# A change to a kernel

A Trainium2 kernel in raw Bass for eight cores. Each change is traced through the code before it is run; then its result is given, and at the end why.

## The inputs

From the reference program:

~~~python
D_MODEL = 2048
BATCH = 8
SEQ = 2048
DEPTH = 1
GRID_W = 64
CTX_LEN = 256
HEAD_DIM = 128
N_HEADS = 8
N_KV_HEADS = 2
Q_PER_KV = N_HEADS // N_KV_HEADS
ATTN_W = N_HEADS * HEAD_DIM
KV_W = N_KV_HEADS * HEAD_DIM
POOL_WINDOWS = (2, 4, 8, 16)
N_POOL_GROUPS = len(POOL_WINDOWS)
POOL_W = D_MODEL // 2
POOL_GROUP_W = POOL_W // N_POOL_GROUPS
MIX_W = POOL_W + ATTN_W
PROJ_W = POOL_W + ATTN_W + 2 * KV_W
D_FF = ((8 * D_MODEL // 3 + 255) // 256) * 256
ROPE_THETA = 10000.0
AXIS_ROT = HEAD_DIM // 2
Q_BLOCK = 128
EPS = 1e-6
N_MOD = 6
kernel_name = "hybrid_pool_gqa_dit_block"
def setup_inputs(seed: int = 0) -> dict:
    key = jax.random.key(seed)
    ks = jax.random.split(key, 18)
    f32 = jnp.float32
    def nrm(k, shape, fan_in, mult=1.0):
        return jax.random.normal(k, shape, f32) * (mult * fan_in ** -0.5)
    return {
        "x": jax.random.normal(ks[0], (BATCH, SEQ, D_MODEL), f32),
        "c": jax.random.normal(ks[1], (BATCH, D_MODEL), f32),
        "ctx": jax.random.normal(ks[2], (BATCH, CTX_LEN, D_MODEL), f32),
        "c_ctx": jax.random.normal(ks[3], (D_MODEL,), f32),
        "w_ada": nrm(ks[4], (DEPTH, D_MODEL, N_MOD * D_MODEL), D_MODEL, 0.5),
        "b_ada": 0.02 * jax.random.normal(ks[5], (DEPTH, N_MOD * D_MODEL), f32),
        "norm_mix": 1.0 + 0.05 * jax.random.normal(ks[6], (DEPTH, D_MODEL), f32),
        "norm_ffn": 1.0 + 0.05 * jax.random.normal(ks[7], (DEPTH, D_MODEL), f32),
        "w_in": nrm(ks[8], (DEPTH, D_MODEL, PROJ_W), D_MODEL),
        "pool_w": nrm(ks[9], (DEPTH, N_POOL_GROUPS, POOL_GROUP_W, POOL_GROUP_W), POOL_GROUP_W),
        "pool_scale": 1.0 + 0.1 * jax.random.normal(ks[10], (DEPTH, POOL_W), f32),
        "q_norm": 1.0 + 0.05 * jax.random.normal(ks[11], (DEPTH, HEAD_DIM), f32),
        "k_norm": 1.0 + 0.05 * jax.random.normal(ks[12], (DEPTH, HEAD_DIM), f32),
        "w_out": nrm(ks[13], (DEPTH, MIX_W, D_MODEL), MIX_W),
        "w_gate": nrm(ks[14], (DEPTH, D_MODEL, D_FF), D_MODEL),
        "w_up": nrm(ks[15], (DEPTH, D_MODEL, D_FF), D_MODEL),
        "w_down": nrm(ks[16], (DEPTH, D_FF, D_MODEL), D_FF),
        "final_norm": 1.0 + 0.05 * jax.random.normal(ks[17], (D_MODEL,), f32),
    }
~~~

## The kernel

This version passes the check below. Parts that the changes do not touch are left out, as marked.

~~~python
import contextlib
import math
import numpy as np
import concourse.bass as bass
import concourse.mybir as mybir
from concourse.bass_utils import run_bass_kernel_spmd
F32 = mybir.dt.float32
BF16 = mybir.dt.bfloat16
AF = mybir.ActivationFunctionType
ALU = mybir.AluOpType
AX = mybir.AxisListType
T = 2048
D = 2048
NT = 16
CTX = 256
DFF = 5632
NF = 44
EPS = 1e-6
POOL_WINDOWS = (2, 4, 8, 16)
ENGS = ("pe", "act", "dve", "pool", "sp")
DEBUG_STOP = None
class Sched:
    def __init__(self):
        self.prog = {e: [] for e in ENGS}
        self.cnt = {}
        self.lastw = {}
        self.readers = {}
        self.seen = {e: {} for e in ENGS}
        self.bg_groups = set()
    def _collect(self, reads, writes):
        toks = {}
        def add(k, v):
            if toks.get(k, 0) < v:
                toks[k] = v
# ... lines 35 to 45 left out
    def _emit_waits(self, eng, toks, skip_self):
        for k in sorted(toks):
            v = toks[k]
            if k == eng and skip_self:
                continue
            if self.seen[eng].get(k, 0) >= v:
                continue
            self.seen[eng][k] = v
            self.prog[eng].append(("wait", k, v))
    def _record(self, tok, reads, writes):
        k, v = tok
        for r in reads:
            d = self.readers.setdefault(r, {})
            if d.get(k, 0) < v:
                d[k] = v
        for w in writes:
            self.lastw[w] = tok
            self.readers[w] = {}
    def op(self, eng, fns, reads=(), writes=(), wars=()):
        if callable(fns):
            fns = [fns]
        toks = self._collect(reads, tuple(writes) + tuple(wars))
        self._emit_waits(eng, toks, skip_self=(eng == "pe"))
        self.cnt[eng] = self.cnt.get(eng, 0) + 1
        tok = (eng, self.cnt[eng])
        self.prog[eng].append(("op", fns, eng, 1))
        self._record(tok, reads, writes)
        return tok
    def dma(self, queue, out, in_, group, reads=(), writes=(), background=False):
        if group not in self.cnt:
            self.cnt[group] = 0
            if background:
                self.bg_groups.add(group)
        toks = self._collect(reads, writes)
        if self.cnt[group] > 0 and toks.get(group, 0) < self.cnt[group]:
            toks[group] = self.cnt[group]
        self._emit_waits(queue, toks, skip_self=False)
        self.cnt[group] += 16
        tok = (group, self.cnt[group])
        self.prog[queue].append(("op", [lambda e, o=out, i=in_: e.dma_start(out=o, in_=i)], group, 16))
        self._record(tok, reads, writes)
        return tok
    def barrier(self):
        toks = {k: v for k, v in self.cnt.items() if v > 0 and k not in self.bg_groups}
        for e in ENGS:
            self._emit_waits(e, dict(toks), skip_self=(e == "pe"))
        self.lastw = {r: t for r, t in self.lastw.items() if t[0] in self.bg_groups}
        self.readers = {}
    def final_wait(self, eng, groups):
        toks = {g: self.cnt[g] for g in groups if self.cnt.get(g, 0) > 0}
        self._emit_waits(eng, toks, skip_self=False)
    def generate(self, nc):
        keys = [k for k, v in self.cnt.items() if v > 0]
        with contextlib.ExitStack() as st:
            sems = {k: st.enter_context(nc.semaphore("s_" + str(k))) for k in keys}
            block = st.enter_context(nc.Block())
            def run(engname):
                def body(e):
                    for item in self.prog[engname]:
                        if item[0] == "wait":
                            e.wait_ge(sems[item[1]], item[2])
                        else:
                            _, fns, semk, inc = item
                            ins = None
                            for f in fns:
                                ins = f(e)
                            ins.then_inc(sems[semk], inc)
                return body
            block.tensor(run("pe"))
            block.scalar(run("act"))
            block.vector(run("dve"))
            block.gpsimd(run("pool"))
            block.sync(run("sp"))
def build_program(debug_stop=None):
    nc = bass.Bass("TRN2", target_bir_lowering=False)
    def din(name, shape):
        return nc.dram_tensor(name, list(shape), F32, kind="ExternalInput").ap()
    x_d = din("x", [T, D])
# ... lines 124 to 126 left out
    vecs_d = din("vecs", [128, 40])
    gq_d = din("gq", [128])
    gk_d = din("gk", [128])
    fn_d = din("fn", [D])
    win_d = din("win", [5, 128, 16, 512])
    pw_d = din("pw", [128, 4, 2, 256])
    wo_d = din("wo", [8, 128, 4096])
    wgu_d = din("wgu", [NF, 128, 4096])
    wd_d = din("wd", [24, 128, 4096])
    cmat_d = din("cmat", [128, 22, 128])
    rope_d = din("rope", [128, 2, 16, 64])
    pfix_d = din("pfix", [128, 4, 2, 8])
    out_d = nc.dram_tensor("out", [T, D], F32, kind="ExternalOutput").ap()
    wo_s = nc.dram_tensor("wo_s", [8, 128, 4096], BF16, kind="Internal").ap()
    wgu_s = nc.dram_tensor("wgu_s", [NF, 128, 4096], BF16, kind="Internal").ap()
    wd_s = nc.dram_tensor("wd_s", [24, 128, 4096], BF16, kind="Internal").ap()
    dbg = {}
    if debug_stop is not None:
        dbg["qT"] = nc.dram_tensor("dbg_qT", [128, 8, T], BF16, kind="ExternalOutput").ap()
        dbg["kT"] = nc.dram_tensor("dbg_kT", [128, 2, T + CTX], BF16, kind="ExternalOutput").ap()
        dbg["V"] = nc.dram_tensor("dbg_V", [128, 18, 256], BF16, kind="ExternalOutput").ap()
        dbg["U"] = nc.dram_tensor("dbg_U", [128, 16, 1024], BF16, kind="ExternalOutput").ap()
        dbg["CP"] = nc.dram_tensor("dbg_CP", [128, 8, T], BF16, kind="ExternalOutput").ap()
        dbg["GB"] = nc.dram_tensor("dbg_GB", [128, 3, D], F32, kind="ExternalOutput").ap()
        dbg["mod"] = nc.dram_tensor("dbg_mod", [128, 64, 2], F32, kind="ExternalOutput").ap()
    s = Sched()
    with contextlib.ExitStack() as st:
        ARENA_W = 53200
        arena = st.enter_context(nc.sbuf_tensor("arena", [128, ARENA_W], F32))
        P = [st.enter_context(nc.psum_tensor("ps%d" % i, [128, 1024], F32)) for i in range(4)]
        def view(off, shape, dt):
            esz = 4 if dt == F32 else 2
            n = 1
            for d_ in shape[1:]:
                n *= d_
            nb = n * esz
            assert off % 4 == 0 and nb % 4 == 0 and off + nb <= ARENA_W * 4, (off, shape)
            a = arena[:, off // 4:(off + nb) // 4]
            if dt != F32:
                a = a.bitcast(dt)
            if len(shape) == 3:
                a = a.rearrange("p (a b) -> p a b", a=shape[1])
            elif len(shape) == 4:
                a = a.rearrange("p (a b c) -> p a b c", a=shape[1], b=shape[2])
            return a
        def bank(b):
            return P[b // 2][:, (b % 2) * 512:(b % 2) * 512 + 512]
        def bank_bf(b, n):
            return bank(b).bitcast(BF16)[:, 0:n * 128].rearrange("p (a b) -> p a b", a=n)
        O_QT = 0
        O_CP = 32768
        O_GB = 65536
        O_SM = 90112
        O_OV = 93696
        QT = view(O_QT, [128, 8, T], BF16)
        CP = view(O_CP, [128, 8, T], BF16)
        GB = view(O_GB, [128, 3, D], F32)
        o = O_SM
        ident = view(o, [128, 128], BF16); o += 256
        ones = view(o, [128, 128], BF16); o += 256
        vecs = view(o, [128, 40], F32); o += 160
        ABv = view(o, [128, 3, 16], F32); o += 192
        modsb = view(o, [128, 64, 2], F32); o += 512
# ... lines 190 to 192 left out
        stat = view(o, [128, 64], F32); o += 256
        pfix = view(o, [128, 4, 2, 8], F32); o += 256
        assert o <= O_OV
        def cat_chunk(j):
            return CP[:, j, :] if j < 8 else QT[:, j - 8, :]
        o = O_OV
        U = view(o, [128, 16, 1024], BF16); o += 32768
        kT = view(o, [128, 2, T + CTX], BF16); o += 9216
        V = view(o, [128, 18, 256], BF16); o += 9216
# ... lines 202 to 210 left out
        QTMP = 5120
        def mk_qtmp(b0):
            return dict(qr=view(b0, [128, 512], BF16), t1=view(b0 + 1024, [128, 4, 64], F32), junk=view(b0 + 1024, [128, 512], F32),
                        t2=view(b0 + 2048, [128, 4, 64], F32), qf=view(b0 + 3072, [128, 512], F32))
# ... lines 215 to 220 left out
        E = [view(o + i * 2048, [128, 1024], BF16) for i in range(3)]; o += 6144
# ... lines 222 to 229 left out
        x1 = view(o, [128, 4, D], F32); o += 32768
        actT = view(o, [128, NF, 512], BF16); o += 45056
        ring = [view(o + i * 8192, [128, 4096], BF16) for i in range(3)]; o += 24576
        xn3 = [view(o + i * 4096, [128, D], BF16) for i in range(2)]; o += 8192
        sg = [view(o + i * 2048, [128, 512], F32) for i in range(2)]; o += 4096
        tmp3 = [view(o + i * 2048, [128, 512], F32) for i in range(2)]; o += 4096
        assert o <= ARENA_W * 4, o
        s.dma("sp", cc, cc_d, "g_sm", writes=["cc"])
        s.dma("sp", vecs, vecs_d, "g_sm", writes=["vecs"])
        s.dma("sp", gqk[:, 0, :], gq_d.partition_broadcast(128), "g_sm", writes=["gq"])
        s.dma("sp", gqk[:, 1, :], gk_d.partition_broadcast(128), "g_sm", writes=["gk"])
        s.dma("sp", rope, rope_d, "g_sm", writes=["rope"])
        s.dma("sp", pfix, pfix_d, "g_sm", writes=["pfix"])
        s.op("act", lambda e: e.activation(out=sc2[:, :, 0], in_=cc[:, 0, :], func=AF.Silu), reads=["cc"], writes=["sc2a"])
        s.op("act", lambda e: e.activation(out=sc2[:, :, 1], in_=cc[:, 1, :], func=AF.Silu), reads=["cc"], writes=["sc2b"])
        s.op("dve", lambda e: e.tensor_copy(out=scbc, in_=sc2[:, :, 0:1].to_broadcast([128, 16, 128])), reads=["sc2a"], writes=["scbc"])
        s.op("dve", lambda e: e.tensor_scalar(out=gqk[:, 0, :], in0=gqk[:, 0, :], scalar1=1.0 / math.sqrt(128.0), scalar2=0.0, op0=ALU.mult, op1=ALU.add),
             reads=["gq"], writes=["gq"])
        pc_list = []
        for kind, src, dst, n in (("wo", wo_d, wo_s, 8), ("wgu", wgu_d, wgu_s, NF), ("wd", wd_d, wd_s, 24)):
            for c in range(n // 4):
                pc_list.append((kind, c, src, dst))
        pc_state = {"i": 0}
        def precast(k=1):
            for _ in range(k):
                i = pc_state["i"]
                if i >= len(pc_list):
                    return
                kind, c, src, dst = pc_list[i]
                s.dma("pool", dst[4 * c:4 * c + 4].rearrange("a p f -> (a p) f"), src[4 * c:4 * c + 4].rearrange("a p f -> (a p) f"),
                      "g_pc%d" % (i % 3), writes=[("scr", kind, c)], background=True)
                pc_state["i"] += 1
        MODBANK = 6
        GBANK = 7
        modps = bank(MODBANK)[:, 0:128].rearrange("p (a b) -> p a b", b=2)
        def wada_chunk(ch, slot, slotkey):
            part = ch // 4
            if part in (2, 5):
                gi = 0 if part == 2 else 1
                cols = slice((ch % 4) * 512, (ch % 4) * 512 + 512)
                fns = [lambda e, kc=kc: e.matmul(bank(GBANK), lhsT=scbc[:, kc, :], rhs=slot[:, kc, :], start=(kc == 0), stop=False) for kc in range(16)]
# ... lines 271 to 332 left out
        def stage_a_all(srcs, hb, a_idx, b_col):
            sl_next = stage_a1(srcs[0])
            for k in range(len(srcs)):
                sl_cur = sl_next
                if k + 1 < len(srcs):
                    sl_next = stage_a1(srcs[k + 1])
                stage_a2(sl_cur, hb, k * 128, a_idx, b_col)
        def inproj_group(slot, slotkey, hb, col0):
            b = 2 + cnt["grp"] % 6
            cnt["grp"] += 1
            sub = col0 // 128
            s.op("pe", [lambda e, kc=kc: e.matmul(bank(b), lhsT=hxB[hb][:, kc, col0:col0 + 128], rhs=slot[:, kc, :], start=(kc == 0), stop=(kc == 15)) for kc in range(16)],
                 reads=[slotkey] + [("hx", hb, sub, kc) for kc in range(16)], writes=[("ps", b)])
            return b
        def qk_post(b, nh, gidx, use_rope, tglob, dst_ap, qi, vdst=None):
            q = qtmp[qi]
            K = lambda name: (name, qi)
            W = nh * 128
# ... lines 351 to 403 left out
        def run_interleaved(gens, until=None):
            active = list(gens)
            while active:
                for g_ in list(active):
                    try:
                        r_ = next(g_)
                        if until is not None and r_ == until:
                            active.remove(g_)
                    except StopIteration:
                        active.remove(g_)
# ... lines 414 to 416 left out
        slot, skey = wring[it % 2], ("wr", it % 2)
        gl = []
        for cs in range(2):
# ... lines 420 to 424 left out
        for m in range(4):
            hb = m % 2
            a2_todo = None
            for n in range(5):
# ... lines 429 to 465 left out
                if n == 4:
                    precast(1)
        run_interleaved(pending)
        s.barrier()
        if debug_stop == 1:
            s.dma("sp", dbg["qT"], QT, "g_dbg", reads=[])
            s.dma("sp", dbg["kT"], kT, "g_dbg")
            s.dma("sp", dbg["V"], V, "g_dbg")
            s.dma("sp", dbg["U"], U, "g_dbg")
            s.dma("sp", dbg["mod"], modsb, "g_dbg")
            s.final_wait("sp", ["g_dbg"])
            s.generate(nc)
            return nc
# ... lines 479 to 482 left out
        def ring2_load():
            i = r2["next"]
            if i >= len(ring2_items):
                return
            s.dma("pool", wring2[i % 2], wada_d[ring2_items[i]], "g_r2_%d" % (i % 2), writes=[("wr2", i % 2)])
            r2["next"] += 1
        ring2_load()
        ring2_load()
        precast(1)
        pb_i = {"i": 0}
        def next_pbank():
            b = pb_i["i"] % 6
            pb_i["i"] += 1
            return b
        for g in range(4):
            w = POOL_WINDOWS[g]
            for i in range(4):
# ... lines 500 to 525 left out
                for dc in range(2):
                    b = next_pbank()
                    s.op("pe", [lambda e, b=b, kc=kc, dc=dc, g=g, psl=psl: e.matmul(bank(b), lhsT=poolw[:, g, kc, dc * 128:(dc + 1) * 128], rhs=pooled[psl][:, kc, :],
                                                                                    start=(kc == 0), stop=(kc == 1)) for kc in range(2)],
                         reads=["poolw", ("pooled", psl, 0), ("pooled", psl, 1)], writes=[("ps", b)])
                    s.op("act", lambda e, b=b, g=g, dc=dc, i=i: e.activation(out=CP[:, g * 2 + dc, i * 512:(i + 1) * 512], in_=bank(b), func=AF.Copy,
                                                                             scale=vecs[:, 32 + g * 2 + dc:33 + g * 2 + dc]),
                         reads=[("ps", b), "vecs"], writes=[("CP", i)])
            precast(1)
        steps = []
        for g in range(2):
            for i in range(4):
                for hh in range(4):
                    for pr in range(9):
                        steps.append((g, i, 4 * g + hh, pr))
        OB, DB = 4, 5
        def emit_qk(si):
            g, i, h, pr = steps[si]
            pp = si % 2
            s.op("pe", [lambda e, c=c, g=g, h=h, i=i, pp=pp, pr=pr: e.matmul(P[pp][:, c * 512:(c + 1) * 512], lhsT=kT[:, g, (2 * pr + c) * 128:(2 * pr + c + 1) * 128],
                                                                                rhs=QT[:, h, i * 512:(i + 1) * 512], start=True, stop=True) for c in range(2)],
                 reads=[("q", h, i)], writes=[("ps", 2 * pp), ("ps", 2 * pp + 1)])
            es = si % 3
            s.op("act", lambda e, pp=pp, es=es: e.activation(out=E[es], in_=P[pp][:], func=AF.Exp), reads=[("ps", 2 * pp), ("ps", 2 * pp + 1)], writes=[("E", es)])
# ... lines 550 to 566 left out
        def wada_rest_step():
            i = wch["i"]
            if i >= 16:
                return
            wada_chunk(8 + i, wring2[i % 2], ("wr2", i % 2))
            ring2_load()
            wch["i"] += 1
        emit_qk(0)
        for si in range(len(steps)):
            if si + 1 < len(steps):
                emit_qk(si + 1)
            emit_pv(si)
            if steps[si][3] == 8:
                itn = si // 9
                if itn % 2 == 1:
                    wada_rest_step()
                if itn % 4 == 3:
                    precast(1)
        while wch["i"] < 16:
            wada_rest_step()
        s.op("dve", lambda e: e.scalar_tensor_tensor(out=ABv[:, 2, :], in0=modsb[:, 48:64, 0], scalar=1.0, in1=vecs[:, 16:32], op0=ALU.add, op1=ALU.mult),
             reads=["modsb", "vecs"], writes=["AB2"])
        s.barrier()
        if debug_stop == 2:
            s.dma("sp", dbg["qT"], QT, "g_dbg")
            s.dma("sp", dbg["CP"], CP, "g_dbg")
            s.dma("sp", dbg["GB"], GB, "g_dbg")
            s.dma("sp", dbg["mod"], modsb, "g_dbg")
            s.final_wait("sp", ["g_dbg"])
            s.generate(nc)
            return nc
        items3 = []
        for i in range(4):
            items3 += [("wo", k, wo_s) for k in range(8)] + [("wgu", k, wgu_s) for k in range(NF)] + [("wd", k, wd_s) for k in range(24)]
        r3 = {"next": 0, "cons": 0}
        def ring3_load():
            i = r3["next"]
            if i >= len(items3):
                return
            kind, k, src = items3[i]
            s.dma("sp", ring[i % 3], src[k], "g_r3_%d" % (i % 3), reads=[("scr", kind, k // 4)], writes=[("r3", i % 3)])
            r3["next"] += 1
        def ring3_take():
            i = r3["cons"]
            r3["cons"] += 1
            return ring[i % 3], ("r3", i % 3)
        ssp = stat[:, 40:56].rearrange("p (a b) -> p a b", a=4)
        def evac_residual(bset, n, gidx, tcount):
            for sq_ in range(4):
                tb = tmp3[tcount["i"] % 2]
                tk = ("tmp3", tcount["i"] % 2)
                jb = sg[tcount["i"] % 2]
                jk = ("sg", tcount["i"] % 2)
                tcount["i"] += 1
                ncols = slice(n * 512, (n + 1) * 512)
                s.op("dve", lambda e, tb=tb, b=bset + sq_, ncols=ncols: e.tensor_tensor(out=tb, in0=bank(b), in1=GB[:, gidx, ncols], op=ALU.mult),
                     reads=[("ps", bset + sq_)], writes=[tk])
                s.op("dve", lambda e, tb=tb, sq_=sq_, ncols=ncols: e.tensor_tensor(out=x1[:, sq_, ncols], in0=tb, in1=x1[:, sq_, ncols], op=ALU.add),
                     reads=[tk, ("x1", sq_)], writes=[("x1", sq_)])
                s.op("act", lambda e, jb=jb, sq_=sq_, ncols=ncols, n=n: e.activation(out=jb, in_=x1[:, sq_, ncols], func=AF.Square, accum_out=ssp[:, sq_, n:n + 1]),
                     reads=[("x1", sq_)], writes=[jk, ("ssp", sq_, n)])
        def rstd_from_partials(sq_):
            ss = stat[:, 16 + sq_:17 + sq_]
            rs = stat[:, 20 + sq_:21 + sq_]
            s.op("dve", lambda e: e.tensor_reduce(out=ss, in_=ssp[:, sq_, :], axis=AX.X, op=ALU.add), reads=[("ssp", sq_, n_) for n_ in range(4)], writes=[("ss3", sq_)])
            s.op("act", lambda e: e.activation(out=ss, in_=ss, func=AF.Sqrt, scale=1.0 / D, bias=EPS), reads=[("ss3", sq_)], writes=[("ss3", sq_)])
            s.op("dve", lambda e: e.reciprocal(out=rs, in_=ss), reads=[("ss3", sq_)], writes=[("rs3", sq_)])
            return rs
        for _ in range(3):
            ring3_load()
        tcount = {"i": 0}
        for i in range(4):
            c0 = i * 512
            for q_ in range(4):
                s.dma("pool", x1[:, q_, :], x_d[c0 + q_ * 128:c0 + (q_ + 1) * 128, :], "g_x3%d" % (q_ % 2), writes=[("x1", q_)])
            if i == 0:
                precast(3)
            for n in range(4):
                bset = 0 if n % 2 == 0 else 4
                for kh in range(2):
                    slot, skey = ring3_take()
                    w3 = slot.rearrange("p (k c) -> p k c", k=8)
                    for sq_ in range(4):
                        s.op("pe", [lambda e, kc=kc, sq_=sq_, kh=kh, bset=bset, w3=w3, c0=c0: e.matmul(bank(bset + sq_), lhsT=cat_chunk(kh * 8 + kc)[:, c0 + sq_ * 128:c0 + (sq_ + 1) * 128],
                                                                                               rhs=w3[:, kc, :], start=(kh == 0 and kc == 0), stop=(kh == 1 and kc == 7))
                                    for kc in range(8)],
                             reads=[skey, ("cat", i)], writes=[("ps", bset + sq_)])
                    ring3_load()
                evac_residual(bset, n, 0, tcount)
            if i == 0:
                precast(3)
            rss = [rstd_from_partials(sq_) for sq_ in range(4)]
            def hf_a1(sq_):
                xb = sq_ % 2
                s.op("act", lambda e, sq_=sq_, xb=xb: e.activation(out=xn3[xb], in_=x1[:, sq_, :], func=AF.Copy, scale=rss[sq_]),
                     reads=[("x1", sq_), ("rs3", sq_)], writes=[("xn3", xb)])
            def hf_a2(sq_, c0=c0, i=i):
                xb = sq_ % 2
                pr = sq_ % 2
                trp = P[pr][:].bitcast(BF16).rearrange("p (j t) -> p j t", j=16)
                s.op("pe", [lambda e, j=j, trp=trp, xb=xb: e.transpose(out=trp[:, j, :], in_=xn3[xb][:, j * 128:(j + 1) * 128], identity=ident) for j in range(16)],
                     reads=[("xn3", xb), "ident"], writes=[("ps", 2 * pr), ("ps", 2 * pr + 1)])
                for j in range(16):
                    s.op("dve", lambda e, j=j, trp=trp, sq_=sq_, c0=c0: e.tensor_scalar(out=cat_chunk(j)[:, c0 + sq_ * 128:c0 + (sq_ + 1) * 128], in0=trp[:, j, :],
                                                                                        scalar1=ABv[:, 2, j:j + 1], scalar2=modsb[:, 32 + j, 0:1], op0=ALU.mult, op1=ALU.add),
                         reads=[("ps", 2 * pr + j // 8), "AB2", "modsb"], writes=[("hf", sq_, j)], wars=[("cat", i)])
            hf_a1(0)
            for sq_ in range(4):
                if sq_ + 1 < 4:
                    hf_a1(sq_ + 1)
                hf_a2(sq_)
            for f in range(NF):
                slot, skey = ring3_take()
                w4 = slot.rearrange("p (g k c) -> p g k c", g=2, k=16)
                gb_, ub_ = 2 * (f % 4), 2 * (f % 4) + 1
                s.op("pe", [lambda e, kc=kc, w4=w4, gb_=gb_, c0=c0: e.matmul(bank(gb_), lhsT=w4[:, 0, kc, :], rhs=cat_chunk(kc)[:, c0:c0 + 512], start=(kc == 0), stop=(kc == 15)) for kc in range(16)]
                     + [lambda e, kc=kc, w4=w4, ub_=ub_, c0=c0: e.matmul(bank(ub_), lhsT=w4[:, 1, kc, :], rhs=cat_chunk(kc)[:, c0:c0 + 512], start=(kc == 0), stop=(kc == 15)) for kc in range(16)],
                     reads=[skey] + [("hf", q_, kc) for q_ in range(4) for kc in range(16)], writes=[("ps", gb_), ("ps", ub_)])
                ring3_load()
                sgb = sg[f % 2]
                s.op("act", lambda e, sgb=sgb, gb_=gb_: e.activation(out=sgb, in_=bank(gb_), func=AF.Silu), reads=[("ps", gb_)], writes=[("sg", f % 2)])
                s.op("dve", lambda e, sgb=sgb, ub_=ub_, f=f: e.tensor_tensor(out=actT[:, f, :], in0=bank(ub_), in1=sgb, op=ALU.mult),
                     reads=[("ps", ub_), ("sg", f % 2)], writes=[("act", f)])
            for n in range(4):
                bset = 0 if n % 2 == 0 else 4
                for j in range(6):
                    slot, skey = ring3_take()
                    w3 = slot.rearrange("p (k c) -> p k c", k=8)
                    nfl = 8 if j < 5 else 4
                    for sq_ in range(4):
                        s.op("pe", [lambda e, fl=fl, j=j, sq_=sq_, bset=bset, w3=w3: e.matmul(bank(bset + sq_), lhsT=actT[:, 8 * j + fl, sq_ * 128:(sq_ + 1) * 128], rhs=w3[:, fl, :],
                                                                                             start=(j == 0 and fl == 0), stop=(8 * j + fl == NF - 1)) for fl in range(nfl)],
                             reads=[skey] + [("act", 8 * j + fl) for fl in range(nfl)], writes=[("ps", bset + sq_)])
                    ring3_load()
                evac_residual(bset, n, 1, tcount)
            for sq_ in range(4):
                rs = rstd_from_partials(sq_)
                s.op("dve", lambda e, sq_=sq_, rs=rs: e.scalar_tensor_tensor(out=x1[:, sq_, :], in0=x1[:, sq_, :], scalar=rs, in1=GB[:, 2, :], op0=ALU.mult, op1=ALU.mult),
                     reads=[("x1", sq_), ("rs3", sq_)], writes=[("x1", sq_)])
                s.dma("pool", out_d[c0 + sq_ * 128:c0 + (sq_ + 1) * 128, :], x1[:, sq_, :], "g_st%d" % (sq_ % 2), reads=[("x1", sq_)])
        s.final_wait("pool", ["g_st0", "g_st1"])
        s.generate(nc)
    return nc
def _pool_consts():
    cm = np.zeros((128, 22, 128), np.float32)
    cm[:, 0, :] = np.eye(128, dtype=np.float32)
    cm[:, 1, :] = 1.0
    pfix = np.zeros((128, 4, 2, 8), np.float32)
    sidx = np.arange(128)[:, None]
    tidx = np.arange(128)[None, :]
    for g, w in enumerate(POOL_WINDOWS):
        h = w // 2
        inwin = ((sidx >= tidx - h) & (sidx < tidx + h)).astype(np.float32)
        eye = np.eye(128, dtype=np.float32)
        self_ = inwin - w * eye
        prev = (sidx - 128 >= tidx - h).astype(np.float32)
        nxt = (sidx + 128 < tidx + h).astype(np.float32)
        cnt_first = np.minimum(np.arange(128) + h, T) - np.maximum(np.arange(128) - h, 0)
        first = inwin - np.diag(cnt_first.astype(np.float32))
        tl = np.arange(128) + (T - 128)
        cnt_last = np.minimum(tl + h, T) - np.maximum(tl - h, 0)
        last = inwin - np.diag(cnt_last.astype(np.float32))
        for k, mtx in enumerate((self_, prev, nxt, first, last)):
            cm[:, 2 + g * 5 + k, :] = mtx
        pfix[:, g, 0, :] = 1.0 / cnt_first[0:8]
        pfix[:, g, 1, :] = 1.0 / cnt_last[120:128]
    return cm, pfix
def _rope_tables():
    n_rows = T // 64
    rows = np.repeat(np.arange(n_rows, dtype=np.float32), 64)
    cols = np.tile(np.arange(64, dtype=np.float32), n_rows)
    freqs = (np.float32(10000.0) ** (-np.arange(0, 64, 2, dtype=np.float32) / np.float32(64))).astype(np.float32)
    ang = np.concatenate([rows[:, None] * freqs, cols[:, None] * freqs], axis=-1).astype(np.float32)
    cos = np.cos(ang).astype(np.float32).reshape(16, 128, 64).transpose(1, 0, 2)
    sin = np.sin(ang).astype(np.float32).reshape(16, 128, 64).transpose(1, 0, 2)
    return np.ascontiguousarray(np.stack([cos, sin], axis=1))
def _prep_shared(c_ctx, w_ada, b_ada, norm_mix, norm_ffn, w_in, pool_w, pool_scale, q_norm, k_norm, w_out, w_gate, w_up, w_down, final_norm):
# ... lines 744 to 751 left out
    vecs[:, 32:40] = np.asarray(pool_scale, f)[0].reshape(8, 128).T
    win = np.ascontiguousarray(np.asarray(w_in, f)[0].reshape(16, 128, 5, 512).transpose(2, 1, 0, 3))
    pw = np.ascontiguousarray(np.asarray(pool_w, f)[0].reshape(4, 2, 128, 256).transpose(2, 0, 1, 3))
    wo = np.asarray(w_out, f)[0].reshape(2, 8, 128, 4, 512).transpose(3, 0, 2, 1, 4)
    wo = np.ascontiguousarray(wo).reshape(8, 128, 4096)
    wg = np.asarray(w_gate, f)[0].reshape(16, 128, NF, 128).transpose(2, 1, 0, 3)
    wu = np.asarray(w_up, f)[0].reshape(16, 128, NF, 128).transpose(2, 1, 0, 3)
    wgu = np.ascontiguousarray(np.stack([wg, wu], axis=2)).reshape(NF, 128, 4096)
    wdn = np.asarray(w_down, f)[0].reshape(NF, 128, 4, 512)
    wd = np.zeros((4, 6, 128, 8, 512), f)
    for j in range(6):
        nfl = 8 if j < 5 else 4
        wd[:, j, :, 0:nfl, :] = wdn[8 * j:8 * j + nfl].transpose(2, 1, 0, 3)
    wd = wd.reshape(24, 128, 4096)
    cm, pfix = _pool_consts()
    return dict(wada=wada, vecs=vecs, gq=np.ascontiguousarray(np.asarray(q_norm, f)[0]), gk=np.ascontiguousarray(np.asarray(k_norm, f)[0]),
                fn=np.ascontiguousarray(np.asarray(final_norm, f)), win=win, pw=pw, wo=wo, wgu=wgu, wd=wd, cmat=cm, rope=_rope_tables(), pfix=pfix)
def make_in_maps(x, c, ctx, c_ctx, **wts):
    shared = _prep_shared(c_ctx, **wts)
    x = np.asarray(x, np.float32)
    c = np.asarray(c, np.float32)
    ctx = np.asarray(ctx, np.float32)
# ... lines 774 to 794 left out
~~~

## The check

Each version is built for the chip and then run in the instruction-level simulator with its race detector on. The run must end, and the outputs must be finite and agree with the reference within bounds. A version can fail by a data race, a semaphore race, a deadlock, NaN or inf, wrong values, a read of memory that it has not written, or a refusal by the build. The simulator fills memory that was never written with NaN and refuses most reads of bytes that still belong to an earlier tile.

## Change 1, to the kernel above

~~~diff
--- before.py
+++ after.py
@@ -132,14 +132,11 @@
     pw_d = din("pw", [128, 4, 2, 256])
     wo_d = din("wo", [8, 128, 4096])
     wgu_d = din("wgu", [NF, 128, 4096])
-    wd_d = din("wd", [24, 128, 4096])
+    wd_d = din("wd", [16, 128, 11 * 512])
     cmat_d = din("cmat", [128, 22, 128])
     rope_d = din("rope", [128, 2, 16, 64])
     pfix_d = din("pfix", [128, 4, 2, 8])
     out_d = nc.dram_tensor("out", [T, D], F32, kind="ExternalOutput").ap()
-    wo_s = nc.dram_tensor("wo_s", [8, 128, 4096], BF16, kind="Internal").ap()
-    wgu_s = nc.dram_tensor("wgu_s", [NF, 128, 4096], BF16, kind="Internal").ap()
-    wd_s = nc.dram_tensor("wd_s", [24, 128, 4096], BF16, kind="Internal").ap()
     dbg = {}
     if debug_stop is not None:
         dbg["qT"] = nc.dram_tensor("dbg_qT", [128, 8, T], BF16, kind="ExternalOutput").ap()
@@ -227,10 +224,11 @@
         Dsb = view(o, [128, 512], F32); o += 2048
         assert o <= ARENA_W * 4
         o = O_OV
-        x1 = view(o, [128, 4, D], F32); o += 32768
-        actT = view(o, [128, NF, 512], BF16); o += 45056
-        ring = [view(o + i * 8192, [128, 4096], BF16) for i in range(3)]; o += 24576
-        xn3 = [view(o + i * 4096, [128, D], BF16) for i in range(2)]; o += 8192
+        x1 = view(o, [128, 8, D], F32); o += 65536
+        O_ACT = o
+        actT = view(o, [128, 11, 1024], BF16); o += 22528
+        xn3 = [view(O_ACT + i * 4096, [128, D], BF16) for i in range(4)]
+        ring = [view(o + i * 11264, [128, 5632], BF16) for i in range(2)]; o += 22528
         sg = [view(o + i * 2048, [128, 512], F32) for i in range(2)]; o += 4096
         tmp3 = [view(o + i * 2048, [128, 512], F32) for i in range(2)]; o += 4096
         assert o <= ARENA_W * 4, o
@@ -245,20 +243,6 @@
         s.op("dve", lambda e: e.tensor_copy(out=scbc, in_=sc2[:, :, 0:1].to_broadcast([128, 16, 128])), reads=["sc2a"], writes=["scbc"])
         s.op("dve", lambda e: e.tensor_scalar(out=gqk[:, 0, :], in0=gqk[:, 0, :], scalar1=1.0 / math.sqrt(128.0), scalar2=0.0, op0=ALU.mult, op1=ALU.add),
              reads=["gq"], writes=["gq"])
-        pc_list = []
-        for kind, src, dst, n in (("wo", wo_d, wo_s, 8), ("wgu", wgu_d, wgu_s, NF), ("wd", wd_d, wd_s, 24)):
-            for c in range(n // 4):
-                pc_list.append((kind, c, src, dst))
-        pc_state = {"i": 0}
-        def precast(k=1):
-            for _ in range(k):
-                i = pc_state["i"]
-                if i >= len(pc_list):
-                    return
-                kind, c, src, dst = pc_list[i]
-                s.dma("pool", dst[4 * c:4 * c + 4].rearrange("a p f -> (a p) f"), src[4 * c:4 * c + 4].rearrange("a p f -> (a p) f"),
-                      "g_pc%d" % (i % 3), writes=[("scr", kind, c)], background=True)
-                pc_state["i"] += 1
         MODBANK = 6
         GBANK = 7
         modps = bank(MODBANK)[:, 0:128].rearrange("p (a b) -> p a b", b=2)
@@ -463,8 +447,6 @@
                         run_interleaved(pending)
                         run_interleaved(gl, "rope_done")
                         pending = gl
-                if n == 4:
-                    precast(1)
         run_interleaved(pending)
         s.barrier()
         if debug_stop == 1:
@@ -488,7 +470,6 @@
             r2["next"] += 1
         ring2_load()
         ring2_load()
-        precast(1)
         pb_i = {"i": 0}
         def next_pbank():
             b = pb_i["i"] % 6
@@ -531,7 +512,6 @@
                     s.op("act", lambda e, b=b, g=g, dc=dc, i=i: e.activation(out=CP[:, g * 2 + dc, i * 512:(i + 1) * 512], in_=bank(b), func=AF.Copy,
                                                                              scale=vecs[:, 32 + g * 2 + dc:33 + g * 2 + dc]),
                          reads=[("ps", b), "vecs"], writes=[("CP", i)])
-            precast(1)
         steps = []
         for g in range(2):
             for i in range(4):
@@ -580,8 +560,6 @@
                 itn = si // 9
                 if itn % 2 == 1:
                     wada_rest_step()
-                if itn % 4 == 3:
-                    precast(1)
         while wch["i"] < 16:
             wada_rest_step()
         s.op("dve", lambda e: e.scalar_tensor_tensor(out=ABv[:, 2, :], in0=modsb[:, 48:64, 0], scalar=1.0, in1=vecs[:, 16:32], op0=ALU.add, op1=ALU.mult),
@@ -596,115 +574,156 @@
             s.generate(nc)
             return nc
         items3 = []
-        for i in range(4):
-            items3 += [("wo", k, wo_s) for k in range(8)] + [("wgu", k, wgu_s) for k in range(NF)] + [("wd", k, wd_s) for k in range(24)]
+        for p in range(2):
+            items3 += [("wo", k) for k in range(8)]
+            for q in range(4):
+                items3 += [("wgu", 11 * q + f) for f in range(11)] + [("wd", 4 * q + n) for n in range(4)]
         r3 = {"next": 0, "cons": 0}
         def ring3_load():
             i = r3["next"]
             if i >= len(items3):
                 return
-            kind, k, src = items3[i]
-            s.dma("sp", ring[i % 3], src[k], "g_r3_%d" % (i % 3), reads=[("scr", kind, k // 4)], writes=[("r3", i % 3)])
+            kind, k = items3[i]
+            src = {"wo": wo_d, "wgu": wgu_d, "wd": wd_d}[kind][k]
+            dst = ring[i % 2] if kind == "wd" else ring[i % 2][:, 0:4096]
+            s.dma("pool", dst, src, "g_r3_%d" % (i % 2), writes=[("r3", i % 2)])
             r3["next"] += 1
         def ring3_take():
             i = r3["cons"]
             r3["cons"] += 1
-            return ring[i % 3], ("r3", i % 3)
-        ssp = stat[:, 40:56].rearrange("p (a b) -> p a b", a=4)
-        def evac_residual(bset, n, gidx, tcount):
-            for sq_ in range(4):
-                tb = tmp3[tcount["i"] % 2]
-                tk = ("tmp3", tcount["i"] % 2)
-                jb = sg[tcount["i"] % 2]
-                jk = ("sg", tcount["i"] % 2)
-                tcount["i"] += 1
-                ncols = slice(n * 512, (n + 1) * 512)
-                s.op("dve", lambda e, tb=tb, b=bset + sq_, ncols=ncols: e.tensor_tensor(out=tb, in0=bank(b), in1=GB[:, gidx, ncols], op=ALU.mult),
-                     reads=[("ps", bset + sq_)], writes=[tk])
-                s.op("dve", lambda e, tb=tb, sq_=sq_, ncols=ncols: e.tensor_tensor(out=x1[:, sq_, ncols], in0=tb, in1=x1[:, sq_, ncols], op=ALU.add),
-                     reads=[tk, ("x1", sq_)], writes=[("x1", sq_)])
-                s.op("act", lambda e, jb=jb, sq_=sq_, ncols=ncols, n=n: e.activation(out=jb, in_=x1[:, sq_, ncols], func=AF.Square, accum_out=ssp[:, sq_, n:n + 1]),
-                     reads=[("x1", sq_)], writes=[jk, ("ssp", sq_, n)])
-        def rstd_from_partials(sq_):
-            ss = stat[:, 16 + sq_:17 + sq_]
-            rs = stat[:, 20 + sq_:21 + sq_]
-            s.op("dve", lambda e: e.tensor_reduce(out=ss, in_=ssp[:, sq_, :], axis=AX.X, op=ALU.add), reads=[("ssp", sq_, n_) for n_ in range(4)], writes=[("ss3", sq_)])
-            s.op("act", lambda e: e.activation(out=ss, in_=ss, func=AF.Sqrt, scale=1.0 / D, bias=EPS), reads=[("ss3", sq_)], writes=[("ss3", sq_)])
-            s.op("dve", lambda e: e.reciprocal(out=rs, in_=ss), reads=[("ss3", sq_)], writes=[("rs3", sq_)])
+            return ring[i % 2], ("r3", i % 2)
+        ssp = stat[:, 16:48].rearrange("p (a b) -> p a b", a=8)
+        tcount = {"i": 0}
+        def evac_residual(b, t, n, gidx, squares):
+            tb = tmp3[tcount["i"] % 2]
+            tk = ("tmp3", tcount["i"] % 2)
+            jb = sg[tcount["i"] % 2]
+            jk = ("sg", tcount["i"] % 2)
+            tcount["i"] += 1
+            ncols = slice(n * 512, (n + 1) * 512)
+            s.op("dve", lambda e: e.tensor_tensor(out=tb, in0=bank(b), in1=GB[:, gidx, ncols], op=ALU.mult), reads=[("ps", b)], writes=[tk])
+            s.op("dve", lambda e: e.tensor_tensor(out=x1[:, t, ncols], in0=tb, in1=x1[:, t, ncols], op=ALU.add),
+                 reads=[tk, ("x1", t, n)], writes=[("x1", t, n)])
+            if squares:
+                s.op("act", lambda e: e.activation(out=jb, in_=x1[:, t, ncols], func=AF.Square, accum_out=ssp[:, t, n:n + 1]),
+                     reads=[("x1", t, n)], writes=[jk, ("ssp", t, n)])
+        def rstd_of(t):
+            ss = stat[:, 48 + t:49 + t]
+            rs = stat[:, 56 + t:57 + t]
+            s.op("dve", lambda e: e.tensor_reduce(out=ss, in_=ssp[:, t, :], axis=AX.X, op=ALU.add), reads=[("ssp", t, n_) for n_ in range(4)], writes=[("ss3", t)])
+            s.op("act", lambda e: e.activation(out=ss, in_=ss, func=AF.Sqrt, scale=1.0 / D, bias=EPS), reads=[("ss3", t)], writes=[("ss3", t)])
+            s.op("dve", lambda e: e.reciprocal(out=rs, in_=ss), reads=[("ss3", t)], writes=[("rs3", t)])
             return rs
-        for _ in range(3):
+        def x1_load(p):
+            for t in range(8):
+                r0 = p * 1024 + t * 128
+                s.dma("sp", x1[:, t, :], x_d[r0:r0 + 128, :], "g_x3%d" % (t % 2), writes=[("x1", t, n) for n in range(4)])
+        def outproj_part(c0, n, kh, slot, skey, tiles):
+            w3 = slot[:, 0:4096].rearrange("p (k c) -> p k c", k=8)
+            for t in tiles:
+                s.op("pe", [lambda e, kc=kc, t=t: e.matmul(bank(t), lhsT=cat_chunk(kh * 8 + kc)[:, c0 + t * 128:c0 + (t + 1) * 128], rhs=w3[:, kc, :],
+                                                           start=(kh == 0 and kc == 0), stop=(kh == 1 and kc == 7)) for kc in range(8)],
+                     reads=[skey, ("cat", c0, t // 4)], writes=[("ps", t)])
+                if kh == 1:
+                    evac_residual(t, t, n, 0, True)
+        def normalize(st):
+            for q_ in range(4):
+                t = st * 4 + q_
+                rs = rstd_of(t)
+                s.op("act", lambda e, t=t, q_=q_, rs=rs: e.activation(out=xn3[q_], in_=x1[:, t, :], func=AF.Copy, scale=rs),
+                     reads=[("rs3", t)] + [("x1", t, n) for n in range(4)], writes=[("xn3", q_)], wars=[("act", f) for f in range(8)])
+        def transposed(c0, st, jh, b0):
+            for jj in range(8):
+                j = jh * 8 + jj
+                b = b0 + jj // 2
+                dst = bank(b).bitcast(BF16)[:, (jj % 2) * 512:(jj % 2) * 512 + 512]
+                s.op("pe", [lambda e, j=j, q_=q_, dst=dst: e.transpose(out=dst[:, q_ * 128:(q_ + 1) * 128], in_=xn3[q_][:, j * 128:(j + 1) * 128], identity=ident)
+                            for q_ in range(4)],
+                     reads=[("xn3", q_) for q_ in range(4)] + ["ident"], writes=[("ps", b)])
+                if jj % 2 == 0:
+                    continue
+                for j2 in (j - 1, j):
+                    src = bank(b).bitcast(BF16)[:, (j2 % 2) * 512:(j2 % 2) * 512 + 512]
+                    hf = cat_chunk(j2)[:, c0 + st * 512:c0 + (st + 1) * 512]
+                    if jj % 4 == 1:
+                        s.op("dve", lambda e, j2=j2, src=src, hf=hf: e.tensor_scalar(out=hf, in0=src, scalar1=ABv[:, 2, j2:j2 + 1], scalar2=modsb[:, 32 + j2, 0:1],
+                                                                                     op0=ALU.mult, op1=ALU.add),
+                             reads=[("ps", b), "AB2", "modsb"], writes=[("hf", st, j2)], wars=[("cat", c0, st)])
+                    else:
+                        s.op("act", lambda e, j2=j2, src=src, hf=hf: e.activation(out=hf, in_=src, func=AF.Identity, scale=ABv[:, 2, j2:j2 + 1], bias=modsb[:, 32 + j2, 0:1]),
+                             reads=[("ps", b), "AB2", "modsb"], writes=[("hf", st, j2)], wars=[("cat", c0, st)])
+        unit = {"i": 0}
+        def gate_up(c0, fl, st, slot, skey):
+            u = unit["i"]
+            unit["i"] += 1
+            w4 = slot[:, 0:4096].rearrange("p (g k c) -> p g k c", g=2, k=16)
+            gb_, ub_ = 2 * (u % 4), 2 * (u % 4) + 1
+            cs = slice(c0 + st * 512, c0 + (st + 1) * 512)
+            for g_, b in ((0, gb_), (1, ub_)):
+                s.op("pe", [lambda e, kc=kc, g_=g_, b=b: e.matmul(bank(b), lhsT=w4[:, g_, kc, :], rhs=cat_chunk(kc)[:, cs], start=(kc == 0), stop=(kc == 15)) for kc in range(16)],
+                     reads=[skey] + [("hf", st, kc) for kc in range(16)], writes=[("ps", b)])
+            sgb = sg[u % 2]
+            s.op("act", lambda e: e.activation(out=sgb, in_=bank(gb_), func=AF.Silu), reads=[("ps", gb_)], writes=[("sg", u % 2)])
+            s.op("dve", lambda e: e.tensor_tensor(out=actT[:, fl, st * 512:(st + 1) * 512], in0=bank(ub_), in1=sgb, op=ALU.mult),
+                 reads=[("ps", ub_), ("sg", u % 2)], writes=[("act", fl, st)], wars=[("xn3", q_) for q_ in range(4)])
+        for _ in range(2):
             ring3_load()
-        tcount = {"i": 0}
-        for i in range(4):
-            c0 = i * 512
-            for q_ in range(4):
-                s.dma("pool", x1[:, q_, :], x_d[c0 + q_ * 128:c0 + (q_ + 1) * 128, :], "g_x3%d" % (q_ % 2), writes=[("x1", q_)])
-            if i == 0:
-                precast(3)
-            for n in range(4):
-                bset = 0 if n % 2 == 0 else 4
+        x1_load(0)
+        for p in range(2):
+            c0 = p * 1024
+            for n in range(3):
                 for kh in range(2):
                     slot, skey = ring3_take()
-                    w3 = slot.rearrange("p (k c) -> p k c", k=8)
-                    for sq_ in range(4):
-                        s.op("pe", [lambda e, kc=kc, sq_=sq_, kh=kh, bset=bset, w3=w3, c0=c0: e.matmul(bank(bset + sq_), lhsT=cat_chunk(kh * 8 + kc)[:, c0 + sq_ * 128:c0 + (sq_ + 1) * 128],
-                                                                                               rhs=w3[:, kc, :], start=(kh == 0 and kc == 0), stop=(kh == 1 and kc == 7))
-                                    for kc in range(8)],
-                             reads=[skey, ("cat", i)], writes=[("ps", bset + sq_)])
+                    outproj_part(c0, n, kh, slot, skey, range(8))
                     ring3_load()
-                evac_residual(bset, n, 0, tcount)
-            if i == 0:
-                precast(3)
-            rss = [rstd_from_partials(sq_) for sq_ in range(4)]
-            def hf_a1(sq_):
-                xb = sq_ % 2
-                s.op("act", lambda e, sq_=sq_, xb=xb: e.activation(out=xn3[xb], in_=x1[:, sq_, :], func=AF.Copy, scale=rss[sq_]),
-                     reads=[("x1", sq_), ("rs3", sq_)], writes=[("xn3", xb)])
-            def hf_a2(sq_, c0=c0, i=i):
-                xb = sq_ % 2
-                pr = sq_ % 2
-                trp = P[pr][:].bitcast(BF16).rearrange("p (j t) -> p j t", j=16)
-                s.op("pe", [lambda e, j=j, trp=trp, xb=xb: e.transpose(out=trp[:, j, :], in_=xn3[xb][:, j * 128:(j + 1) * 128], identity=ident) for j in range(16)],
-                     reads=[("xn3", xb), "ident"], writes=[("ps", 2 * pr), ("ps", 2 * pr + 1)])
-                for j in range(16):
-                    s.op("dve", lambda e, j=j, trp=trp, sq_=sq_, c0=c0: e.tensor_scalar(out=cat_chunk(j)[:, c0 + sq_ * 128:c0 + (sq_ + 1) * 128], in0=trp[:, j, :],
-                                                                                        scalar1=ABv[:, 2, j:j + 1], scalar2=modsb[:, 32 + j, 0:1], op0=ALU.mult, op1=ALU.add),
-                         reads=[("ps", 2 * pr + j // 8), "AB2", "modsb"], writes=[("hf", sq_, j)], wars=[("cat", i)])
-            hf_a1(0)
-            for sq_ in range(4):
-                if sq_ + 1 < 4:
-                    hf_a1(sq_ + 1)
-                hf_a2(sq_)
-            for f in range(NF):
-                slot, skey = ring3_take()
-                w4 = slot.rearrange("p (g k c) -> p g k c", g=2, k=16)
-                gb_, ub_ = 2 * (f % 4), 2 * (f % 4) + 1
-                s.op("pe", [lambda e, kc=kc, w4=w4, gb_=gb_, c0=c0: e.matmul(bank(gb_), lhsT=w4[:, 0, kc, :], rhs=cat_chunk(kc)[:, c0:c0 + 512], start=(kc == 0), stop=(kc == 15)) for kc in range(16)]
-                     + [lambda e, kc=kc, w4=w4, ub_=ub_, c0=c0: e.matmul(bank(ub_), lhsT=w4[:, 1, kc, :], rhs=cat_chunk(kc)[:, c0:c0 + 512], start=(kc == 0), stop=(kc == 15)) for kc in range(16)],
-                     reads=[skey] + [("hf", q_, kc) for q_ in range(4) for kc in range(16)], writes=[("ps", gb_), ("ps", ub_)])
-                ring3_load()
-                sgb = sg[f % 2]
-                s.op("act", lambda e, sgb=sgb, gb_=gb_: e.activation(out=sgb, in_=bank(gb_), func=AF.Silu), reads=[("ps", gb_)], writes=[("sg", f % 2)])
-                s.op("dve", lambda e, sgb=sgb, ub_=ub_, f=f: e.tensor_tensor(out=actT[:, f, :], in0=bank(ub_), in1=sgb, op=ALU.mult),
-                     reads=[("ps", ub_), ("sg", f % 2)], writes=[("act", f)])
-            for n in range(4):
-                bset = 0 if n % 2 == 0 else 4
-                for j in range(6):
+            (sl0, sk0), (sl1, sk1) = ring3_take(), ring3_take()
+            outproj_part(c0, 3, 0, sl0, sk0, range(4))
+            outproj_part(c0, 3, 1, sl1, sk1, range(4))
+            normalize(0)
+            outproj_part(c0, 3, 0, sl0, sk0, range(4, 8))
+            ring3_load()
+            outproj_part(c0, 3, 1, sl1, sk1, range(4, 8))
+            ring3_load()
+            transposed(c0, 0, 0, 0)
+            transposed(c0, 0, 1, 0)
+            normalize(1)
+            for q in range(4):
+                f0 = 0
+                if q == 0:
+                    (sl0, sk0), (sl1, sk1) = ring3_take(), ring3_take()
+                    unit["i"] = 0
+                    gate_up(c0, 0, 0, sl0, sk0)
+                    gate_up(c0, 1, 0, sl1, sk1)
+                    transposed(c0, 1, 0, 4)
+                    transposed(c0, 1, 1, 4)
+                    gate_up(c0, 0, 1, sl0, sk0)
+                    ring3_load()
+                    gate_up(c0, 1, 1, sl1, sk1)
+                    ring3_load()
+                    f0 = 2
+                for fl in range(f0, 11):
                     slot, skey = ring3_take()
-                    w3 = slot.rearrange("p (k c) -> p k c", k=8)
-                    nfl = 8 if j < 5 else 4
-                    for sq_ in range(4):
-                        s.op("pe", [lambda e, fl=fl, j=j, sq_=sq_, bset=bset, w3=w3: e.matmul(bank(bset + sq_), lhsT=actT[:, 8 * j + fl, sq_ * 128:(sq_ + 1) * 128], rhs=w3[:, fl, :],
-                                                                                             start=(j == 0 and fl == 0), stop=(8 * j + fl == NF - 1)) for fl in range(nfl)],
-                             reads=[skey] + [("act", 8 * j + fl) for fl in range(nfl)], writes=[("ps", bset + sq_)])
+                    for st in range(2):
+                        gate_up(c0, fl, st, slot, skey)
                     ring3_load()
-                evac_residual(bset, n, 1, tcount)
-            for sq_ in range(4):
-                rs = rstd_from_partials(sq_)
-                s.op("dve", lambda e, sq_=sq_, rs=rs: e.scalar_tensor_tensor(out=x1[:, sq_, :], in0=x1[:, sq_, :], scalar=rs, in1=GB[:, 2, :], op0=ALU.mult, op1=ALU.mult),
-                     reads=[("x1", sq_), ("rs3", sq_)], writes=[("x1", sq_)])
-                s.dma("pool", out_d[c0 + sq_ * 128:c0 + (sq_ + 1) * 128, :], x1[:, sq_, :], "g_st%d" % (sq_ % 2), reads=[("x1", sq_)])
-        s.final_wait("pool", ["g_st0", "g_st1"])
+                for n in range(4):
+                    slot, skey = ring3_take()
+                    w3 = slot.rearrange("p (k c) -> p k c", k=11)
+                    for t in range(8):
+                        s.op("pe", [lambda e, fl=fl, t=t, w3=w3: e.matmul(bank(t), lhsT=actT[:, fl, t * 128:(t + 1) * 128], rhs=w3[:, fl, :], start=(fl == 0), stop=(fl == 10))
+                                    for fl in range(11)],
+                             reads=[skey] + [("act", fl, t // 4) for fl in range(11)], writes=[("ps", t)])
+                        evac_residual(t, t, n, 1, q == 3)
+                    ring3_load()
+            for t in range(8):
+                rs = rstd_of(t)
+                allk = [("x1", t, n) for n in range(4)]
+                s.op("dve", lambda e, t=t, rs=rs: e.scalar_tensor_tensor(out=x1[:, t, :], in0=x1[:, t, :], scalar=rs, in1=GB[:, 2, :], op0=ALU.mult, op1=ALU.mult),
+                     reads=allk + [("rs3", t)], writes=allk)
+                s.dma("sp", out_d[c0 + t * 128:c0 + (t + 1) * 128, :], x1[:, t, :], "g_st%d" % (t % 2), reads=allk)
+            if p == 0:
+                x1_load(1)
+        s.final_wait("sp", ["g_st0", "g_st1"])
         s.generate(nc)
     return nc
 def _pool_consts():
@@ -757,12 +776,8 @@
     wg = np.asarray(w_gate, f)[0].reshape(16, 128, NF, 128).transpose(2, 1, 0, 3)
     wu = np.asarray(w_up, f)[0].reshape(16, 128, NF, 128).transpose(2, 1, 0, 3)
     wgu = np.ascontiguousarray(np.stack([wg, wu], axis=2)).reshape(NF, 128, 4096)
-    wdn = np.asarray(w_down, f)[0].reshape(NF, 128, 4, 512)
-    wd = np.zeros((4, 6, 128, 8, 512), f)
-    for j in range(6):
-        nfl = 8 if j < 5 else 4
-        wd[:, j, :, 0:nfl, :] = wdn[8 * j:8 * j + nfl].transpose(2, 1, 0, 3)
-    wd = wd.reshape(24, 128, 4096)
+    wd = np.asarray(w_down, f)[0].reshape(4, 11, 128, 4, 512).transpose(0, 3, 2, 1, 4)
+    wd = np.ascontiguousarray(wd).reshape(16, 128, 11 * 512)
     cm, pfix = _pool_consts()
     return dict(wada=wada, vecs=vecs, gq=np.ascontiguousarray(np.asarray(q_norm, f)[0]), gk=np.ascontiguousarray(np.asarray(k_norm, f)[0]),
                 fn=np.ascontiguousarray(np.asarray(final_norm, f)), win=win, pw=pw, wo=wo, wgu=wgu, wd=wd, cmat=cm, rope=_rope_tables(), pfix=pfix)
~~~

### Trace

1. Hunks in order.
- Inputs: `wd_d` becomes [16, 128, 5632]; the scratch tensors `wo_s`, `wgu_s`, `wd_s` go.
- Layout: `x1` holds 8 tiles; `actT` is [128, 11, 1024]; four `xn3` buffers lie on `actT` at `O_ACT`; `ring` has 2 slots of 5632 bf16.
- `precast` and all its calls go.
- `items3`, `ring3_load`: weights are loaded from DRAM on "pool" with a cast, groups `g_r3_0/1`.
- `evac_residual`, `rstd_of`: `ssp` is stat 16:48, ss 48:56, rs 56:64; keys are `("x1", t, n)`.
- New helpers `x1_load`, `outproj_part`, `normalize`, `transposed`, `gate_up`; banks 0-7.
- Main loop: 2 passes of 1024 tokens, 4 FFN quarters of 11 chunks.
- Host: `wd` is reshaped to 4 quarters × 4 column blocks.

2. Space. `O_OV` = 93696. Adding 65536 gives 159232 (`O_ACT`); +22528 = 181760; +22528 = 204288; +4096 +4096 = 212480. The limit is 53200 × 4 = 212800, so 320 bytes remain and the assert holds. Stat columns end at 56 + 7 + 1 = 64, the width of `stat`.

3. Weight loads. `wd` after transpose(0, 3, 2, 1, 4) is (quarter, n, partition, fl, 512), so index 4q+n matches `("wd", 4 * q + n)`. Does the cast suit the queue? The source is F32, the ring is BF16, and the issuing queue is "pool". The Trainium skill's page on DMA says a cast during DMA belongs to the GpSimd path, so the move from "sp" to "pool" is needed and present. The removed scratch tensors had readers only in the old `ring3_load`, now also gone. This closes.

4. Ring counting. Two loads precede the loop. For n = 0..2, six takes use items 0-5, each followed by a load, so `next` = 8. Items 6 and 7 sit in slots 0 and 1. `ring3_load()` for item 8 comes after the last use of `sl0`, and for item 9 after the last use of `sl1`. In q = 0, items 8 and 9 are held, and each slot reloads after its second `gate_up`. Each load writes `("r3", i % 2)`, which the PE ops name as a read. The ring holds.

5. Banks in output projection. `bank(t)`, t = 0..7, one group per bank, start at kh = 0, kc = 0 and stop at kh = 1, kc = 7. The next n restarts bank t after `evac_residual` reads `("ps", t)` on DVE. For n = 3, tiles 0-3 finish in banks 0-3 and tiles 4-7 in banks 4-7. No bank holds two open groups.

6. Operands. `transposed` writes bf16 through TensorE into a bank viewed as 1024 bf16 columns; each j takes 512 of them, four 128-wide writes, contiguous and even. The evacuation reads bf16 from PSUM on VectorE or ScalarE, which the Trainium skill's PSUM page allows at element-aligned addresses. ACT uses per-partition scale and bias, which that engine accepts as pointer operands. `jj % 4 == 1` picks DVE for jj = 1, 5 and ACT for jj = 3, 7, and both j of one bank go to the same engine. Nothing illegal appears.

7. Overlay, in bytes from `O_ACT`. `xn3[q_]` covers [4096 q_, 4096 q_ + 4096). `actT[:, fl, :]` covers [2048 fl, 2048 fl + 2048), and st = 0 takes its first 1024 bytes. So `xn3` covers fl 0..7. `actT[:, 0, 0:512]` is bytes 0-1023, which is `xn3[0]` columns 0-511. `actT[:, 1, 0:512]` is bytes 2048-3071, which is `xn3[0]` columns 1024-1535.

8. `normalize` guards with `wars=[("act", f) for f in range(8)]`, yet `gate_up` writes `("act", fl, st)`. The names never meet. Is p = 1 then unordered against pass 0's down projection reading `actT`? `normalize(0)` in p = 1 reads `("rs3", t)`, which comes from squares of `x1` after pass 1's output projection in `bank(t)`. That PE work follows pass 0's down matmuls, and the skill's TensorE page states that matmuls complete in program order. The chain PE → DVE → ACT orders it. The missing name is covered there.

9. Now p = 0, q = 0. Issue order: `transposed(c0, 0, ...)` twice, `normalize(1)`, then `gate_up(c0, 0, 0, ...)`, `gate_up(c0, 1, 0, ...)`, and only then `transposed(c0, 1, 0, 4)` and `transposed(c0, 1, 1, 4)`. After `normalize(1)`, `xn3[0]` holds tile 4, not yet transposed. Does the DVE product of `gate_up(c0, 0, 0)` wait until it is?

10. That op has `wars=[("xn3", q_) for q_ in range(4)]`. At the time it is traced, the last writer of `("xn3", 0)` is ACT in `normalize(1)`, and `_record` emptied its readers with `self.readers[w] = {}`. The transposes of tile 4 are not traced yet, so no reader token exists for them. The DVE write therefore waits for ACT's fill and then writes bytes 0-1023 of it.

11. Does the later PE transpose wait for that DVE write? Its reads are `("xn3", q_)` and "ident", its write `("ps", 4)`. `op` passes wars only to `_collect`; `_record(tok, reads, writes)` does not register them, so the writer of `("xn3", 0)` is still ACT. `_collect` is partly left out, but its inputs here contain no `("act", 0, 0)`. The readers of `("ps", 4)` are the earlier DVE evacuation of tile 4, n = 3. PE's earlier DVE waits, for `hf` of st = 0 and for banks 0-3, also lie before the product. So the transposes of j = 0..3, reading `xn3[0]` columns 0-511, and the DVE write of `actT[:, 0, 0:512]` have no order between them in either direction. The DVE op waits only for the matmuls of `ub_` = 1, which precede the transposes on PE.

12. The second pair. `transposed(c0, 1, 1, 4)` starts with j = 8, bank 4 again, and must wait for DVE's reading of bank 4 for j = 0, 1 (jj = 1). DVE issues that after both products, so j = 8..11, columns 1024-1535, are read after `actT[:, 1, 0:512]` has been written there. These are finite but foreign values in tile 4's FFN input, on every schedule. So the overlay is both unordered and destructive.

13. Remaining places. `gate_up(c0, 0, 1)` and later calls come after the st = 1 transposes are traced, so their wars find PE readers. `x1_load(1)` writes `("x1", t, n)`, read by the stores. Output stores alternate two groups on "sp", and `final_wait` covers both. No further fault shows.

14. Ranking. The unordered PE read of `xn3[0]` columns 0-511 against the DVE write of `actT[:, 0, 0:512]` has no wait on any schedule and is met in pass 0, long before outputs are compared. The overwritten columns of step 12 would give wrong values at the end. With the race detector on, the forecast is a data race in SBUF as the first failure.

Verdict before the run: it fails with a data race (chance of passing: 3 in 100).

### Result

The version failed with a data race.

~~~text
RaceCondition: Single-core race (core 0)
READ(arena) without proper synchronization with prior op WRITE(arena) which is DVE instruction #1030, but this READ is only synchronized with DVE instructions through #1029.
Prior Instruction I-21107 : DVE TensorTensor out=[dt.bfloat16@arena_set+79616:[[106400, 128], [1, 512]]] in=[dt.float32@ps0_set+512:[[1024, 128], [1, 512]], dt.float32@arena_set+51072:[[53200, 128], [1, 512]]] op=AluOpType.mult  update:S[s_dve]++1
Current Instruction I-6473 :  PE Matmult out=[dt.bfloat16@ps2_set:[[2048, 128], [1, 128]]] in=[dt.bfloat16@arena_set+45056:[[106400, 128], [1, 128]], dt.bfloat16@arena_set+79616:[[106400, 128], [1, 128]]] start_tensor_calc=True stop_tensor_calc=True is_transpose=True tile_size=(128, 128) tile_position=(0, 0) 
~~~

## Trying a fix

Step 11 found this: DVE #1030 is the product of `gate_up(c0, 0, 0)` into `actT[:, 0, 0:512]`; the unordered PE transpose reads `xn3[0]`, both at element 79616. Moving `xn3` past chunks 0 and 1 keeps the issue order. The mismatched `("act", f)` names of step 8 are mended too.

~~~diff
--- before.py
+++ after.py
@@ -228,5 +228,5 @@
         O_ACT = o
         actT = view(o, [128, 11, 1024], BF16); o += 22528
-        xn3 = [view(O_ACT + i * 4096, [128, D], BF16) for i in range(4)]
+        xn3 = [view(O_ACT + 4096 + i * 4096, [128, D], BF16) for i in range(4)]
         ring = [view(o + i * 11264, [128, 5632], BF16) for i in range(2)]; o += 22528
         sg = [view(o + i * 2048, [128, 512], F32) for i in range(2)]; o += 4096
@@ -632,5 +632,5 @@
                 rs = rstd_of(t)
                 s.op("act", lambda e, t=t, q_=q_, rs=rs: e.activation(out=xn3[q_], in_=x1[:, t, :], func=AF.Copy, scale=rs),
-                     reads=[("rs3", t)] + [("x1", t, n) for n in range(4)], writes=[("xn3", q_)], wars=[("act", f) for f in range(8)])
+                     reads=[("rs3", t)] + [("x1", t, n) for n in range(4)], writes=[("xn3", q_)], wars=[("act", f, h_) for f in range(2, 10) for h_ in range(2)])
         def transposed(c0, st, jh, b0):
             for jj in range(8):
~~~

`xn3` now covers bytes 4096 to 20479 of the 22528 in `actT`, chunks 2 to 9. The two early products touch only bytes 0 to 4095, so steps 11 and 12 both close. Chunks 2 onward are traced after the transposes, whose readers their wars find. The new wars name only earlier operations, so no cycle arises. The untested down projection and second pass remain the risk. Chance of passing: 90 in 100.

The patched version passed the check.

The run confirms that moving `xn3` clears the reported race and that both passes end within bounds; it was not run on a chip. The patch cures the fault and keeps the overlay and the issue order. The renamed `wars` in `normalize` were not tested alone, so they are not proven necessary. In `gate_up`, chunks 0, 1 and 10 could drop their `("xn3", q_)` wars, since they share no bytes with `xn3` in the patched layout.

## Why change 1 failed

The deciding rule is in the code: `op` orders an access only against tokens already recorded under its names, a name passed in `wars` is not recorded for later operations, and neither buffer's name stands for the bytes it shares with the other. In the kernel before the change, `xn3` had its own 8192 bytes.

A chip is harmed: bank 4 makes the j = 8 to 11 transposes follow the DVE write of `actT[:, 1, 0:512]` over their source, so tile 4 is corrupted.

The trace in hindsight. The forecast was right, by the true cause; steps 9 to 11 decided it. Step 11 is false in "The DVE op waits only for the matmuls": it also waits for ACT's Silu in `sg[0]` and, as step 10 says, the `xn3` fill. The finding stands.

Step 12's foreign values were not shown by a run of their own; bank 4 and DVE order prove them, and the patched version lacks them because chunk 1 no longer overlaps `xn3[0]`. Step 8's unmatched `("act", f)` was harmless through the chain it gives. Step 11 leaned on the partly omitted `_collect`; the message confirms its result.

To carry over. When a change overlays one buffer on another and traces writes of the new tenant before the old one's last reads, compare the byte ranges chunk by chunk, because a tracker that works by names orders only accesses already recorded.
